# Attention for the later prompt tiles: query-major paired head outputs, normalisation moved after the value product, and a transpose back into the feature layout

A Trainium2 kernel in raw Bass, reviewed for correctness before it was run.

## The reference

~~~python
import math
import jax, jax.numpy as jnp
from jax import lax
import numpy as np
D_MODEL = 1024
BATCH = 1
SEQ = 512
DEPTH = 1
DEC_BATCH = 8
DEC_SEQ = 4
PAST_LEN = 1024
PAGE_SIZE = 128
D_MIX = D_MODEL
D_A = D_MIX // 4
G_A = 4
GD_A = D_A // G_A
CHUNK = 128
HEAD_DIM = 64
H_B = (D_MIX - D_A) // HEAD_DIM
D_B = H_B * HEAD_DIM
D_IN = 2 * D_A + 3 * D_B
DILATED = ((128, 1), (512, 4), (2048, 16))
WIN_MAX = max(w for w, _ in DILATED)
QBLK = 128
ROT_DIM = HEAD_DIM // 4
ROPE_THETA = 500000.0
PEER_HEADS = 8
N_KEYS = 128
N_EXPERTS = N_KEYS * N_KEYS
D_KEY = 256
DK_HALF = D_KEY // 2
TOPK = 16
TOK_BLK = 256
EPS = 1e-6
NEG = -1e30
kernel_name = "hybrid_gmlp_dilated_peer_step"
def rmsnorm(x, g):
    xf = x.astype(jnp.float32)
    y = xf * lax.rsqrt(jnp.mean(xf * xf, axis=-1, keepdims=True) + EPS)
    return y.astype(x.dtype) * g
def layernorm(x, g, b):
    xf = x.astype(jnp.float32)
    mu = jnp.mean(xf, axis=-1, keepdims=True)
    var = jnp.mean(jnp.square(xf - mu), axis=-1, keepdims=True)
    y = (xf - mu) * lax.rsqrt(var + EPS)
    return y.astype(x.dtype) * g + b
def rope_partial(x, pos):
    inv = ROPE_THETA ** (-jnp.arange(0, ROT_DIM, 2, dtype=jnp.float32) / ROT_DIM)
    ang = pos.astype(jnp.float32)[:, None] * inv[None, :]
    cos = jnp.cos(ang)[:, None, :]
    sin = jnp.sin(ang)[:, None, :]
    xr = x[..., :ROT_DIM].astype(jnp.float32)
    x1, x2 = xr[..., :ROT_DIM // 2], xr[..., ROT_DIM // 2:]
    rot = jnp.concatenate([x1 * cos - x2 * sin, x2 * cos + x1 * sin], axis=-1)
    return jnp.concatenate([rot.astype(x.dtype), x[..., ROT_DIM:]], axis=-1)
def mix_projection(h, w_in, ln_g, ln_b, pos):
    proj = h @ w_in
    lead = proj.shape[:-1]
    u = proj[..., :D_A]
    vn = layernorm(proj[..., D_A:2 * D_A], ln_g, ln_b)
    o = 2 * D_A
    q = proj[..., o:o + D_B].reshape(lead + (H_B, HEAD_DIM))
    k = proj[..., o + D_B:o + 2 * D_B].reshape(lead + (H_B, HEAD_DIM))
    v = proj[..., o + 2 * D_B:o + 3 * D_B].reshape(lead + (H_B, HEAD_DIM))
    q = rope_partial(q, pos) * (HEAD_DIM ** -0.5)
    k = rope_partial(k, pos)
    return u, vn, q, k, v
def gmlp_chunk_prompt(u, vn, w_s, b_s):
    B, S, _ = u.shape
    nc = S // CHUNK
    w = w_s * jnp.tril(jnp.ones((CHUNK, CHUNK), w_s.dtype))
    vr = vn.reshape(B, nc, CHUNK, G_A, GD_A)
    mixed = jnp.einsum('gij,bcjgd->bcigd', w, vr) + b_s.T[None, None, :, :, None]
    return u * mixed.reshape(B, S, D_A)
def gmlp_chunk_sample(u, vn, w_s, b_s):
    Bd, Sd, _ = u.shape
    w = (w_s * jnp.tril(jnp.ones((CHUNK, CHUNK), w_s.dtype)))[:, :Sd, :Sd]
    vr = vn.reshape(Bd, Sd, G_A, GD_A)
    mixed = jnp.einsum('gij,bjgd->bigd', w, vr) + b_s[:, :Sd].T[None, :, :, None]
    return u * mixed.reshape(Bd, Sd, D_A)
def dilated_branch_prompt(q, k, v, window, dil):
    B, S, H, HD = q.shape
    L = S // dil
    wn = window // dil
    nb = -(-L // QBLK)
    Lp = nb * QBLK
    def to_res(t):
        t = t.reshape(B, L, dil, H, HD).transpose(0, 2, 1, 3, 4)
        return jnp.pad(t, ((0, 0), (0, 0), (0, Lp - L), (0, 0), (0, 0)))
    def kblocks(t):
        t = jnp.pad(t, ((0, 0), (0, 0), (QBLK, 0), (0, 0), (0, 0)))
        t = t.reshape(B, dil, nb + 1, QBLK, H, HD)
        return jnp.concatenate([t[:, :, :-1], t[:, :, 1:]], axis=3)
    qb = to_res(q).reshape(B, dil, nb, QBLK, H, HD)
    kb = kblocks(to_res(k))
    vb = kblocks(to_res(v))
    s = jnp.einsum('brnqhd,brnkhd->brnhqk', qb, kb).astype(jnp.float32)
    qi = jnp.arange(QBLK)[None, :, None]
    kk = jnp.arange(2 * QBLK)[None, None, :]
    blk = jnp.arange(nb)[:, None, None]
    dist = QBLK + qi - kk
    key_idx = (blk - 1) * QBLK + kk
    valid = (dist >= 0) & (dist <= wn) & (key_idx >= 0)
    s = jnp.where(valid[None, None, :, None], s, NEG)
    m = jnp.max(s, axis=-1, keepdims=True)
    p = jnp.exp(s - m)
    den = jnp.sum(p, axis=-1)
    o = jnp.einsum('brnhqk,brnkhd->brnqhd', p.astype(v.dtype), vb)
    o = o / jnp.swapaxes(den, -1, -2)[..., None].astype(o.dtype)
    lse = m[..., 0] + jnp.log(den)
    o = o.reshape(B, dil, Lp, H, HD)[:, :, :L].transpose(0, 2, 1, 3, 4).reshape(B, S, H, HD)
    lse = jnp.swapaxes(lse, -1, -2).reshape(B, dil, Lp, H)[:, :, :L]
    lse = lse.transpose(0, 2, 1, 3).reshape(B, S, H)
    return o, lse
def dilated_branch_sample(q, k_all, v_all, window, dil, buf):
    Sd = q.shape[1]
    wn = window // dil
    idx = buf + jnp.arange(Sd)[:, None] - dil * jnp.arange(wn + 1)[None, :]
    valid = idx >= 0
    idc = jnp.clip(idx, 0, None)
    kg = k_all[:, idc]
    vg = v_all[:, idc]
    s = jnp.einsum('bqhd,bqkhd->bqhk', q, kg).astype(jnp.float32)
    s = jnp.where(valid[None, :, None, :], s, NEG)
    m = jnp.max(s, axis=-1, keepdims=True)
    p = jnp.exp(s - m)
    den = jnp.sum(p, axis=-1)
    o = jnp.einsum('bqhk,bqkhd->bqhd', p.astype(v_all.dtype), vg) / den[..., None].astype(v_all.dtype)
    lse = m[..., 0] + jnp.log(den)
    return o, lse
def combine_branches(outs, lses):
    alpha = jax.nn.softmax(jnp.stack(lses, axis=0), axis=0)
    o = jnp.sum(alpha[..., None].astype(outs[0].dtype) * jnp.stack(outs, axis=0), axis=0)
    return o.reshape(o.shape[:-2] + (D_B,))
def peer_ffn(x, w_q, sub_keys, u_tab, v_tab):
    lead = x.shape[:-1]
    xt = x.reshape(-1, D_MODEL)
    T = xt.shape[0]
    nblk = -(-T // TOK_BLK)
    xt = jnp.pad(xt, ((0, nblk * TOK_BLK - T), (0, 0))).reshape(nblk, TOK_BLK, D_MODEL)
    def block(xb):
        q = (xb @ w_q).reshape(TOK_BLK, PEER_HEADS, 2, DK_HALF)
        s = jnp.einsum('thcd,hcnd->thcn', q, sub_keys).astype(jnp.float32)
        s1, i1 = lax.top_k(s[:, :, 0], TOPK)
        s2, i2 = lax.top_k(s[:, :, 1], TOPK)
        cand = (s1[..., :, None] + s2[..., None, :]).reshape(TOK_BLK, PEER_HEADS, TOPK * TOPK)
        cid = (i1[..., :, None] * N_KEYS + i2[..., None, :]).reshape(TOK_BLK, PEER_HEADS, TOPK * TOPK)
        top_s, pos = lax.top_k(cand, TOPK)
        eid = jnp.take_along_axis(cid, pos, axis=-1)
        g = jax.nn.softmax(top_s, axis=-1).astype(xb.dtype)
        hid = jax.nn.gelu(jnp.einsum('thkd,td->thk', u_tab[eid], xb), approximate=False)
        return jnp.einsum('thk,thkd->td', g * hid, v_tab[eid])
    y = lax.map(block, xt).reshape(nblk * TOK_BLK, D_MODEL)[:T]
    return y.reshape(lead + (D_MODEL,))
def setup_inputs(seed: int = 0) -> dict:
    key = jax.random.key(seed)
    ks = jax.random.split(key, 20)
    buf = min(WIN_MAX, PAST_LEN)
    f32 = jnp.float32
    nrm = lambda k, shape, sc: jax.random.normal(k, shape, f32) * sc
    return {
        "x_prompt": nrm(ks[0], (BATCH, SEQ, D_MODEL), 1.0),
        "x_sample": nrm(ks[1], (DEC_BATCH, DEC_SEQ, D_MODEL), 1.0),
        "cache_k_win": nrm(ks[2], (DEPTH, DEC_BATCH, buf, H_B, HEAD_DIM), 1.0),
        "cache_v_win": nrm(ks[3], (DEPTH, DEC_BATCH, buf, H_B, HEAD_DIM), 1.0),
        "attn_norm": 1.0 + nrm(ks[4], (DEPTH, D_MODEL), 0.02),
        "w_in": nrm(ks[5], (DEPTH, D_MODEL, D_IN), D_MODEL ** -0.5),
        "ln_v_g": 1.0 + nrm(ks[6], (DEPTH, D_A), 0.02),
        "ln_v_b": nrm(ks[7], (DEPTH, D_A), 0.02),
        "w_s": nrm(ks[8], (DEPTH, G_A, CHUNK, CHUNK), CHUNK ** -0.5),
        "b_s": 1.0 + nrm(ks[9], (DEPTH, G_A, CHUNK), 0.1),
        "w_out": nrm(ks[10], (DEPTH, D_MIX, D_MODEL), D_MIX ** -0.5),
        "ffn_norm": 1.0 + nrm(ks[11], (DEPTH, D_MODEL), 0.02),
        "peer_w_q": nrm(ks[12], (DEPTH, D_MODEL, PEER_HEADS * D_KEY), D_MODEL ** -0.5),
        "peer_sub_keys": nrm(ks[13], (DEPTH, PEER_HEADS, 2, N_KEYS, DK_HALF), DK_HALF ** -0.5),
        "peer_u": nrm(ks[14], (DEPTH, N_EXPERTS, D_MODEL), D_MODEL ** -0.5),
        "peer_v": nrm(ks[15], (DEPTH, N_EXPERTS, D_MODEL), 0.25),
        "final_norm": 1.0 + nrm(ks[16], (D_MODEL,), 0.02),
    }
def reference(x_prompt, x_sample, cache_k_win, cache_v_win, attn_norm, w_in, ln_v_g, ln_v_b,
              w_s, b_s, w_out, ffn_norm, peer_w_q, peer_sub_keys, peer_u, peer_v, final_norm):
    S = x_prompt.shape[1]
    Sd = x_sample.shape[1]
    buf = cache_k_win.shape[2]
    buf_p = min(WIN_MAX, S)
    pos_p = jnp.arange(S)
    pos_s = PAST_LEN + jnp.arange(Sd)
    xp, xs = x_prompt, x_sample
    kp_list, vp_list, ks_list, vs_list, gv_list = [], [], [], [], []
    for l in range(DEPTH):
        h = rmsnorm(xp, attn_norm[l])
        u, vn, q, k, v = mix_projection(h, w_in[l], ln_v_g[l], ln_v_b[l], pos_p)
        a_out = gmlp_chunk_prompt(u, vn, w_s[l], b_s[l])
        res = [dilated_branch_prompt(q, k, v, w, r) for (w, r) in DILATED]
        b_out = combine_branches([o for o, _ in res], [s for _, s in res])
        xp = xp + jnp.concatenate([a_out, b_out], axis=-1) @ w_out[l]
        xp = xp + peer_ffn(rmsnorm(xp, ffn_norm[l]), peer_w_q[l], peer_sub_keys[l], peer_u[l], peer_v[l])
        kp_list.append(k[:, S - buf_p:])
        vp_list.append(v[:, S - buf_p:])
        h = rmsnorm(xs, attn_norm[l])
        u, vn, q, k, v = mix_projection(h, w_in[l], ln_v_g[l], ln_v_b[l], pos_s)
        a_out = gmlp_chunk_sample(u, vn, w_s[l], b_s[l])
        k_all = jnp.concatenate([cache_k_win[l].astype(k.dtype), k], axis=1)
        v_all = jnp.concatenate([cache_v_win[l].astype(v.dtype), v], axis=1)
        res = [dilated_branch_sample(q, k_all, v_all, w, r, buf) for (w, r) in DILATED]
        b_out = combine_branches([o for o, _ in res], [s for _, s in res])
        xs = xs + jnp.concatenate([a_out, b_out], axis=-1) @ w_out[l]
        xs = xs + peer_ffn(rmsnorm(xs, ffn_norm[l]), peer_w_q[l], peer_sub_keys[l], peer_u[l], peer_v[l])
        ks_list.append(k)
        vs_list.append(v)
        gv_list.append(vn)
    y_prompt = rmsnorm(xp, final_norm)
    y_sample = rmsnorm(xs, final_norm)
    k_win_prompt = jnp.stack(kp_list, axis=0)
    v_win_prompt = jnp.stack(vp_list, axis=0)
    k_win_sample_new = jnp.stack(ks_list, axis=0)
    v_win_sample_new = jnp.stack(vs_list, axis=0)
    gmlp_v_sample = jnp.stack(gv_list, axis=0)
    return (y_prompt, y_sample, k_win_prompt, v_win_prompt, k_win_sample_new, v_win_sample_new, gmlp_v_sample)
_drawn_inputs = setup_inputs
def setup_inputs(seed=0):
    import zlib
    import numpy as np
    out = dict(_drawn_inputs(seed))
    spreads = {}
    factors = {'attn_norm': 2.829,
     'ln_v_g': 19.484,
     'ln_v_b': 20.205,
     'ffn_norm': 9.695,
     'final_norm': 23.367}
    for name, (base, spread) in spreads.items():
        noise = np.random.default_rng([zlib.crc32(name.encode()), seed]).standard_normal(out[name].shape)
        drawn = base * np.exp(spread * noise) if base else spread * noise
        out[name] = __import__('jax').numpy.asarray(drawn.astype(out[name].dtype))
    for name, factor in factors.items():
        out[name] = (out[name] * factor).astype(out[name].dtype)
    return out
~~~

## The kernel before

This version passed the check below.

Parts that the change does not touch are left out, as marked.

~~~python
import math
from contextlib import ExitStack
import numpy as np
import concourse.bass as bass
from concourse import mybir
from concourse.alu_op_type import AluOpType as ALU
ACT = mybir.ActivationFunctionType
AX = mybir.AxisListType
F32 = mybir.dt.float32
U32 = mybir.dt.uint32
P = 128
D = 1024
KD = D // P
SEQ = 512
NB, NS = 8, 4
NSAMP = NB * NS
PAST = 1024
DA, DB, NH, HD = 256, 768, 12, 64
GA = 4
PAIRS = NH // 2
TOK = SEQ + NSAMP
TILES = [(t * P, P) for t in range(SEQ // P)] + [(SEQ, NSAMP)]
NT = len(TILES)
SAMP = NT - 1
HALF = DB // 2
CHUNKS = [("uv", 0, 2 * DA)] + [(n, 2 * DA + i * DB + j * HALF, HALF)
                                for i, n in enumerate("qkv") for j in range(2)]
BRANCHES = ((128, 1), (512, 4), (2048, 16))
NEG = -1e30
EPS = 1e-6
STRIDED = 128
NEAR = 512
CK = STRIDED + NEAR
NEWK = NSAMP
SROWS = NH * NS
SCOLS = CK + NEWK
CG, NCG = 32, 3
OUT_COLS = ((0, 192), (192, 384), (384, 512))
GROWS = SROWS // NCG
HEADS = 8
NKEYS = 128
TOPK = 16
SLOTS = HEADS * TOPK
UR, VR, XR = 6, 12, 6
DG = 4
RING = 3
GROUPS = P // NSAMP
LINKS = 12
STEPS = [HEADS] * (NT - 1) + [HEADS // GROUPS]
FIRST = [sum(STEPS[:t]) for t in range(NT)]
NSTEP = sum(STEPS)
DOTS_FIRST, DOTS_PROJ = 12, 75
ROUTE_PROJ = {1: 2, 7: 3, 13: 4, 20: 5}
ROUTE_ATT = {1: 6, 7: 7}
ROUTE_STEP = {g: [g + 2] for g in range(8, 24)} | {g: [2 * g - 22, 2 * g - 21] for g in range(24, 31)}
TOPS_ATT, EID_SAMPLE = 15, 5
JOBS_AHEAD = 3
def build(nc, x_p, x_s, k_cache, v_cache, gains, gain_cols, w_in, ln_gb, w_sT, b_sT, w_out, w_q, keysT, uv_tab,
# ... lines 59 to 61 left out
    with ctx:
        def sb(name, n, dt=F32):
            return ctx.enter_context(nc.sbuf_tensor(name, [P, n], dt))
        def sem(name):
            return ctx.enter_context(nc.semaphore(name))
# ... lines 67 to 80 left out
        PIECE = KD * 512
        w_o_half = [cut(area_w, (1 + i) * PIECE, KD // 2, D) for i in range(2)]
        WQ = KD * 2 * P
        wq_first = [cut(area_w, h * WQ, KD, 2 * P) for h in range(2 * RING)] + [cut(area_v, DB, KD, 2 * P), cut(area_x, 5 * HALF, KD, 2 * P)]
        kc = [cut(area_w, (1 + s) * PIECE, PAIRS, CK) for s in range(2)]
        VC_SPLIT = 3
# ... lines 87 to 104 left out
        xn_first = u_ring[UR - 1]
        featT = cut(area_t, 0, KD, TOK)
        x_tile = [x_first] + [cut(area_x, t * D, D) for t in range(1, NT)]
        SR = 4
        k_stage = [cut(area_x, (s if s < 2 else s + 3) * HALF, HALF) for s in range(2 * NT)]
        q_stage = [cut(area_x, s * HALF, HALF) for s in (2, 3, 4, 12, 9, 10, 11, 8)]
        rope_a, rope_b = [cut(area_v, NT * DB - 2 * 3 * 96 + s * 3 * 96, 3 * 96) for s in range(2)]
        q_stage_first = [cut(area_r, 2 * PAIRS * TOK + (UR - 1) * D + s * HALF, HALF) for s in range(2)]
        q_col_first = [cut(area_x, 2 * HALF + c * P, P) for c in range(2)]
        REST = TOK - P
        q_col_rest = [cut(area_x, c * REST, REST) for c in range(2)]
        score = [cut(area_x, s * SCOLS, SCOLS) for s in range(SR)]
        probT = [cut(area_x, SR * SCOLS + s * 512, 512) for s in range(2)]
        score_first = [cut(area_r, 2 * PAIRS * TOK + s * P, P) for s in range(SR)]
        probT_first = [cut(area_r, 2 * PAIRS * TOK + (SR + s) * P, P) for s in range(4)]
        probT_pair = [cut(area_r, 2 * PAIRS * TOK + (SR + 2 * s) * P, 2 * P) for s in range(2)]
        QB = PAIRS * CG
        q_blk = [cut(area_x, SR * SCOLS + 1024 + s * QB, QB) for s in range(2)]
        OROWS = (NCG - 1) * CG + GROWS
        o_stage = cut(area_x, SR * SCOLS + 1024 + 2 * QB, DB // NCG)
        v_tok = cut(area_v, 0, NT, DB)
        u_tok = cut(area_v, NT * DB, NT, DA)
        vn = cut(area_v, NT * (DB + DA), NT, DA)
        xn_tile = [xn_first] + [cut(area_v, (t - 1) * D, D) for t in range(1, NT)]
        y_junk = cut(area_v, NT * D, D)
        logc = cut(area_c, 0, 512)
        smask = cut(area_c, 512, CK)
        snew = cut(area_c, 1152, NB, NEWK)
        lngb = cut(area_c, 1408, 2, DA)
        w_s = cut(area_c, 1920, GA * P)
        tril = cut(area_c, 2432, P)
        rope_ab = cut(area_c, 2560, 2 * 192)
        rope = cut(area_c, 2944, NT * 32)
# ... lines 138 to 141 left out
        lnst = cut(area_c, 3288, NT * 8)
        wd = [cut(area_c, g * D, D) for g in range(3)] + [cut(area_v, (NT - 1) * D, D)]
        diag = [cut(area_c, s * P, P) for s in range(DG)]
        eye_samp = cut(area_c, D, NSAMP)
        w_col = cut(area_c, D + P, SLOTS)
        bent = cut(area_c, D + 2 * P, SLOTS)
        den = cut(area_v, (NT + 1) * D, NSTEP)
        eid_samp = cut(area_c, 3072, SLOTS)
        gate_samp = cut(area_c, 3200, SLOTS)
# ... lines 151 to 181 left out
        bank = [ctx.enter_context(nc.psum_tensor(f"bank{i}", [P, 2, 512], F32)) for i in range(4)]
# ... lines 183 to 196 left out
        kc_in, vc_in = [sem(f"kc_in{s}") for s in range(2)], [sem(f"vc_in{s}") for s in range(2)]
        k_out, v_out, y_out = sem("k_out"), sem("v_out"), sem("y_out")
        dv = sem("dv")
        eps_set, summed, ln_stats, ln_root = sem("eps_set"), sem("summed"), sem("ln_stats"), sem("ln_root")
        squared, h_ready, h_turned, hT_ready = sem("squared"), sem("h_ready"), sem("h_turned"), sem("hT_ready")
        proj_done, proj_read = sem("proj_done"), sem("proj_read")
        vn_ready = sem("vn_ready")
        roped, qk_turned, qkT_ready = sem("roped"), sem("qk_turned"), sem("qkT_ready")
        ws_ready, wsb_ready = sem("ws_ready"), sem("wsb_ready")
        mixed_done, gated, g_turned, gT_ready = sem("mixed_done"), sem("gated"), sem("g_turned"), sem("gT_ready")
        qb_ready, scored, masked, exped, summed_up, normed = (sem("qb_ready"), sem("scored"), sem("masked"), sem("exped"),
                                                              sem("summed_up"), sem("normed"))
        p_turned, pT_ready, pv_done, att_ready = sem("p_turned"), sem("pT_ready"), sem("pv_done"), sem("att_ready")
        o_copied, o_turned = sem("o_copied"), sem("o_turned")
        out_done, x2_ready, squared2, xn_ready = sem("out_done"), sem("x2_ready"), sem("squared2"), sem("xn_ready")
        xn_turned, xnT_ready = sem("xn_turned"), sem("xnT_ready")
        qz, wz = sem("qz"), sem("wz")
        q_done, q_copied = [sem(f"q_done{c}") for c in range(2)], [sem(f"q_copied{c}") for c in range(2)]
        s_done, s_ready = sem("s_done"), sem("s_ready")
        tops_exped = sem("tops_exped")
        u_landed = [sem(f"u_landed{s}") for s in range(UR)]
        v_landed = [sem(f"v_landed{s}") for s in range(VR)]
        x_landed = [sem(f"x_landed{s}") for s in range(XR)]
        x_free, hid_ready, bent_ready, col_ready, diag_ready = (sem("x_free"), sem("hid_ready"), sem("bent_ready"),
                                                                sem("col_ready"), sem("diag_ready"))
        head_exped, head_gated, summed_den = sem("head_exped"), sem("head_gated"), sem("summed_den")
        eye_ready, numbered = sem("eye_ready"), sem("numbered")
# ... lines 224 to 233 left out
        NC = len(CHUNKS)
        UNITS = [(c, 0) for c in range(NC)] + [(c, t) for c in range(NC) for t in range(1, NT)]
        QK = [(c, t) for c, t in UNITS if CHUNKS[c][0] in "qk"]
        qk_at = {u: i for i, u in enumerate(QK)}
        KS = [(c, t) for c, t in QK if CHUNKS[c][0] == "k"]
        k_at = {u: i for i, u in enumerate(KS)}
        NQ0 = 4
        MIX_AT = {0: 4} | {t: NC + 14 + 2 * (t - 1) for t in range(1, NT)}
        STATS_AT = {0: 0} | {t: NC + t - 1 for t in range(1, NT)}
        APPLY_AT = {t: STATS_AT[t] + (2 if t == 0 else 5) for t in range(NT)}
        ROTATE_AT, TURN_AT = {}, {}
# ... lines 245 to 255 left out
        def loads_through(m):
            return sum(piece(i) == piece(m) for i in range(m + 1))
        def units_through(m):
            return m + 1 if m < NC else NC + (NT - 1) * (m - NC + 1)
        ATT, GROUP = [], []
        for pr in range(PAIRS):
            GROUP.append([len(ATT), len(ATT) + 1])
            ATT += [(2 * pr, 0), (2 * pr + 1, 0)]
        NG0, NU0 = len(GROUP), len(ATT)
        n_pairs = PAIRS * (NT - 2)
        for i in range(n_pairs):
            pr, t = i // (NT - 2), 1 + i % (NT - 2)
            GROUP.append([len(ATT), len(ATT) + 1])
            ATT += [(2 * pr, t), (2 * pr + 1, t)]
            if i % 2 == 1 and i // 2 < NB:
                GROUP.append([len(ATT)])
                ATT.append(("s", i // 2))
        NG = len(GROUP)
        samp_at = {b: ATT.index(("s", b)) for b in range(NB)}
        samp_group = {b: GROUP.index([samp_at[b]]) for b in range(NB)}
        NORMED = [sum(ATT[i][0] != "s" for i in range(u + 1)) for u in range(len(ATT))]
        def grouped(t):
            return t == SAMP
        def span(u):
            return (P, (u[1] + 1) * P) if u[0] != "s" else (NCG * CG, SCOLS)
        def score_of(u):
            return score_first[u % SR] if u < NU0 else score[u % SR]
        def prob_of(u):
            return probT_first[u % 4] if u < NU0 else probT[u % 2]
        def score_psum(u, n):
            return half(u % 2)[:, 0:n] if ATT[u][0] != "s" else wide(0, n)
        U_OF = [SLOTS] * (NT - 1) + [SLOTS // GROUPS]
        U_END = [sum(U_OF[:t + 1]) for t in range(NT)]
        V_OF = [n for _, n in TILES]
        X_END = [U_END[t] - U_END[0] for t in range(NT)]
        def x_slot(i):
            return (i + 1) % XR
        BY_DVE = [h * TOPK + j for h in range(HEADS - JOBS_AHEAD) for j in (4, 5, 9, 10)]
        def by_pe(i):
            return i - sum(d < i for d in BY_DVE)
        def tile_of(i):
            return next(t for t in range(NT) if i < U_END[t])
        N_ITER = NG - NG0 + 3
        ROOM = [1 if t == SAMP else {"uv": 10, "q": 6, "k": 6, "v": 8}[CHUNKS[c][0]] for c, t in UNITS[NC:]]
        def dots_by_unit(u):
            return DOTS_FIRST + (DOTS_PROJ - DOTS_FIRST) * sum(ROOM[:u - NC + 1]) // sum(ROOM)
        def dots_in_group(i, j):
            if not NG0 <= i < NG:
# ... lines 304 to 309 left out
        JOBS = [(h, [0]) for h in range(HEADS)] + [(h, list(range(1, NT))) for h in range(HEADS)]
        SCORED = [(t, h) for h, ts in JOBS for t in ts]
# ... lines 312 to 331 left out
        N_FIRST, N_CONST = 7, 1 + 2 * NB + 1 + 2
        H_BANK = {0: 2, 1: 0, 2: 0, 3: 0, 4: 0}
        SQUARE_AT = {3: (1,), 4: (2,), 5: (3, 4)}
        NORM_AT = {3: 1, 4: 2, 5: 3, 6: 4}
        @block.sync
        def _(sp):
# ... lines 338 to 414 left out
            for t, (a, n) in enumerate(TILES):
                dst, a = (v_p, a) if t < SAMP else (v_s, 0)
                sp.dma_start(dst[a:a + n, :], v_tok[0:n, t, :]).then_inc(v_out, 16)
            sp.wait_ge(vn_ready, NT)
            sp.dma_start(gv_s, vn[0:NSAMP, SAMP, :]).then_inc(v_out, 16)
            sp.wait_ge(v_out, 16 * (NT + 1))
            sp.wait_ge(g_turned, NT)
            sp.wait_ge(roped, len(QK))
            load_vc(1)
            for b in range(NB):
# ... lines 425 to 429 left out
                else:
                    sp.wait_ge(route_link, HEADS * LINKS)
                    for h in range(3):
                        load_wq(wq_ring[h], h, wq_again[h])
                sp.wait_ge(pv_done, samp_at[b] + 1)
                if b + 2 < NB:
                    load_vc(b + 2)
                elif b == NB - 2:
                    load_w_o_cols(1)
            sp.wait_ge(pv_done, len(ATT))
            sp.wait_ge(qb_ready, NB)
            sp.wait_ge(o_turned, NB)
# ... lines 442 to 455 left out
            sp.wait_ge(k_out, 16 * 2 * NT)
            sp.wait_ge(v_out, 16 * (NT + 1))
        @block.tensor
        def _(pe):
            pe.wait_ge(ident_in, 16)
            def turn(out, src, n):
                return pe.transpose(out, src, ident[0:n, 0:n])
            def keep_clock(n):
# ... lines 464 to 536 left out
            def scores(u):
                unit = ATT[u]
                sample = unit[0] == "s"
                if u >= 1 and (sample or ATT[u - 1][0] == "s"):
                    pe.wait_ge(masked, u)
                elif u >= 2:
                    pe.wait_ge(masked, u - 1)
                if not sample:
                    h, t = unit
                    r0, pr = HD * (h % 2), h // 2
                    n = (t + 1) * P
                    mm = pe.matmul(score_psum(u, n), qT[r0:r0 + HD, pr, t * P:(t + 1) * P], kT[r0:r0 + HD, pr, 0:n],
                                   start=True, stop=True)
                else:
# ... lines 551 to 555 left out
                    pe.wait_ge(kc_in[b % 2], 16 * (b // 2 + 1))
                    for lo, hi, src in ((0, 512, kc[b % 2][:, :, 0:512]), (512, CK, kc[b % 2][:, :, 512:CK]),
                                        (CK, SCOLS, kT[:, :, SEQ:TOK])):
                        for i in range(2):
                            for g in range(NCG):
                                pr = 2 * g + i
                                mm = pe.matmul(wide(0, D)[CG * g:CG * g + CG, lo:hi],
                                               q_blk[b % 2][:, pr * CG:(pr + 1) * CG],
                                               src[:, pr, :], start=(i == 0), stop=(i == 1))
                mm.then_inc(scored, 1)
            def turn_probs(u):
                r, n = span(ATT[u])
                if ATT[u][0] != "s":
                    pe.wait_ge(normed, NORMED[u])
                else:
                    pe.wait_ge(exped, u + 1)
                if u >= 2:
                    pe.wait_ge(pT_ready, u - 1)
                for j, a in enumerate(range(0, n, P)):
                    w = min(P, n - a)
                    if ATT[u][0] != "s":
                        mm = turn(half(4 + u % 2)[0:w, j * r:(j + 1) * r], score_of(u)[0:r, a:a + w], r)
                    else:
                        rows = ident[0:r, 0:r].rearrange("p (g w) -> p g w", w=CG)[:, :, 0:GROWS]
                        out = half(4 + u % 2)[0:w, j * SROWS:(j + 1) * SROWS].rearrange("p (g w) -> p g w", w=GROWS)
                        mm = pe.matmul(out, score_of(u)[0:r, a:a + w], rows, start=True, stop=True)
                mm.then_inc(p_turned, 1)
            def outputs(us):
                for u in us:
                    pe.wait_ge(pT_ready, u + 1)
                    if u >= 2:
                        pe.wait_ge(att_ready, u - 1)
                u, unit, out = us[0], ATT[us[0]], half(6 + us[0] % 2)
                if unit[0] != "s":
                    t = unit[1]
                    for j in range(t + 1):
                        for u in us:
                            h = ATT[u][0]
                            r0 = HD * (h % 2)
                            mm = pe.matmul(half(6 + u % 2)[r0:r0 + HD, 0:P], v_tok[:, j, h * HD:(h + 1) * HD],
                                           prob_of(u)[:, j * P:(j + 1) * P], start=(j == 0), stop=(j == t))
                            if j == t and u == us[0]:
                                mm.then_inc(pv_done, 1)
                else:
                    b = unit[1]
                    pe.wait_ge(vc_in[b % 2], 16 * (1 + b % 2) * (b // 2 + 1))
                    for j in range(CK // P + 1):
                        new = j == CK // P
                        nk = NEWK if new else P
                        if new:
                            v = v_tok[0:NEWK, SAMP]
                        elif b % 2 == 0:
                            v = vc_even[:, j]
                        else:
                            v = vc_odd[j // VC_SPLIT][:, j % VC_SPLIT]
                        for g in range(NCG):
                            rows = CG if g < NCG - 1 else GROWS
                            a = j * SROWS + g * GROWS
                            mm = pe.matmul(out[CG * g:CG * g + rows, 0:DB // NCG], prob_of(u)[0:nk, a:a + rows],
                                           v[:, g * (DB // NCG):(g + 1) * (DB // NCG)], start=(j == 0), stop=new)
                mm.then_inc(pv_done, 1)
            def turn_outputs(u):
                pe.wait_ge(o_copied, ATT[u][1] + 1)
                for c in range(2):
                    mm = turn(half(6 + u % 2)[:, c * OROWS:(c + 1) * OROWS], o_stage[0:OROWS, c * P:(c + 1) * P], OROWS)
                mm.then_inc(o_turned, 1)
            def attend(lo, hi):
                def group(i):
                    return GROUP[i] if lo <= i < hi else []
                for i in range(lo, hi + 3):
                    for u in group(i):
                        scores(u)
                    for u in group(i - 3):
                        if ATT[u][0] == "s":
                            turn_outputs(u)
                    for u in group(i - 1):
                        turn_probs(u)
                    if group(i - 2):
                        outputs(group(i - 2))
            def turn_pair(g):
                pe.wait_ge(normed, 2 * g + 2)
                if g >= 2:
                    pe.wait_ge(pT_ready, 2 * (g - 1))
                for j, u in enumerate(GROUP[g]):
                    turn(half(4 + g % 2)[:, j * P:(j + 1) * P], score_of(u)[:, 0:P], P).then_inc(p_turned, 1)
            def output_pair(g):
                pe.wait_ge(pT_ready, 2 * g + 2)
                if g >= 2:
                    pe.wait_ge(att_ready, 2 * (g - 1))
                for j, u in enumerate(GROUP[g]):
                    h = ATT[u][0]
                    pe.matmul(half(6 + g % 2)[HD * j:HD * j + HD, 0:P], v_tok[:, 0, h * HD:(h + 1) * HD],
                              prob_of(u), start=True, stop=True).then_inc(pv_done, 1)
            def project_first(k):
                m = KD // 2
                if k % m == 0:
                    pe.wait_ge(w_out_in[k // m], 16)
                if k >= 2:
                    pe.wait_ge(att_ready, 2 * (k - 1))
                for c in range(2):
                    mm = pe.matmul(half(2 + c), featT[:, k, 0:P], w_o_half[k // m][:, k % m, c * 512:(c + 1) * 512],
                                   start=(k == 0), stop=(k == KD - 1))
                    if k == KD - 1:
# ... lines 659 to 749 left out
            def turn_eid():
                pe.wait_ge(eidx_ready, HEADS)
                turn(half(0)[:, 0:P], eidx[:], P).then_inc(eid_turned, 1)
            def turn_weights():
                pe.wait_ge(w_ready, 1)
                turn(half(7)[:, 0:P], hid[0], P).then_inc(w_turned, 1)
            def start_sum(t):
                n = TILES[t][1]
# ... lines 758 to 826 left out
            attend(NG0, NG)
            pe.wait_ge(att_ready, len(ATT))
            pe.wait_ge(w_out_again[0], 16)
            project_out(1, 0)
# ... lines 831 to 867 left out
        def _(act):
            def copy(out, src, scale=1.0):
                return nc.scalar.activation(out, src, ACT.Copy, scale=scale)
            ssq, rms, rstd, rstd_q = small[:, 0:8], small[:, 8:16], small[:, 16:24], small[:, 16 + NT:17 + NT]
# ... lines 872 to 892 left out
            def copy_qkT(i):
# ... lines 894 to 898 left out
                src = half(4 + i % 2)[:, 0:3 * P].rearrange("p (k n) -> p k n", k=3)[:, :, 0:n]
                copy(dst[:, b:b + 3, a:a + n], src).then_inc(qkT_ready, 1)
            def read_projection(u):
                c, t = UNITS[u]
# ... lines 903 to 907 left out
                if kind == "uv":
                    copy(u_tok[0:n, t, :], ps[0:n, 0:DA], unit)
                    raw = ps[CG:CG + n, 0:DA] if grouped(t) else ps[0:n, DA:2 * DA]
                    copy(vn[0:n, t, :], raw, unit).then_inc(proj_read, 1)
                    return
                if kind == "v":
# ... lines 914 to 929 left out
            def root_ln(t):
                n = TILES[t][1]
                st = lnst[0:n, 8 * t:8 * t + 8]
                act.wait_ge(ln_stats, t + 1)
                nc.scalar.activation(st[:, 5:6], st[:, 7:8], ACT.Sqrt, bias=eps[0:n, :]).then_inc(ln_root, 1)
            def copy_gT(t):
                a, n = TILES[t]
                act.wait_ge(g_turned, t + 1)
                src = half(6 + t % 2)[:, 0:2 * P].rearrange("p (k n) -> p k n", k=2)[:, :, 0:n]
                copy(featT[:, 0:2, a:a + n], src).then_inc(gT_ready, 1)
            def exps(u):
                r, n = span(ATT[u])
                act.wait_ge(masked, u + 1)
                st = att[:, 4 * (u % (2 * SR)):4 * (u % (2 * SR)) + 4]
                nc.scalar.activation(score_of(u)[0:r, 0:n], score_of(u)[0:r, 0:n], ACT.Exp, bias=st[0:r, 0:1],
                                     scale=-1.0, accum_out=st[0:r, 2:3]).then_inc(exped, 1)
            def copy_pT(u):
                r, n = span(ATT[u])
                act.wait_ge(p_turned, u + 1)
                if u >= 2:
                    act.wait_ge(pv_done, u - 1)
                if ATT[u][0] != "s":
                    copy(prob_of(u)[:, 0:n], half(4 + u % 2)[:, 0:n]).then_inc(pT_ready, 1)
                else:
                    m = CK // P * SROWS
                    copy(prob_of(u)[:, 0:m], half(4 + u % 2)[:, 0:m])
                    copy(prob_of(u)[0:NEWK, m:m + SROWS], half(4 + u % 2)[0:NEWK, m:m + SROWS]).then_inc(pT_ready, 1)
            def sample_queries(b):
                if b >= 2:
                    act.wait_ge(scored, samp_at[b - 2] + 1)
                for i in range(2):
                    for s in range(2):
                        c = i * 2 * NS + s * NS
                        dst = q_blk[b % 2].rearrange("p (r w) -> p r w", w=CG)[HD * s:HD * s + HD, i::2, c:c + NS]
                        ins = copy(dst, qT[HD * s:HD * s + HD, i::2, SEQ + NS * b:SEQ + NS * b + NS])
                ins.then_inc(qb_ready, 1)
            def attend(lo, hi):
                def group(i):
                    return GROUP[i] if lo <= i < hi else []
                for i in range(lo, hi + 3):
                    for u in group(i - 3):
                        if ATT[u][0] == "s":
                            store_sample(u)
                    for u in group(i):
                        exps(u)
                    for u in group(i - 1):
                        copy_pT(u)
                    for u in group(i - 2):
                        if ATT[u][0] != "s":
                            store_heads(u)
                        else:
                            stage_sample(u)
                    for u in group(i):
                        if ATT[u][0] == "s" and ATT[u][1] + 2 < NB:
                            sample_queries(ATT[u][1] + 2)
                    if i - NG0 == TOPS_ATT:
                        exp_tops(0)
            def copy_pair(g):
                act.wait_ge(p_turned, 2 * g + 2)
                if g >= 2:
                    act.wait_ge(pv_done, 2 * (g - 1))
                copy(probT_pair[g % 2], half(4 + g % 2)[:, 0:2 * P]).then_inc(pT_ready, 2)
            def store_pair(g):
                act.wait_ge(pv_done, 2 * g + 2)
                copy(featT[:, 2 + g, 0:P], half(6 + g % 2)[:, 0:P]).then_inc(att_ready, 2)
            def attend_first():
                for i in range(NG0 + 2):
                    if i < NG0:
                        for u in GROUP[i]:
                            exps(u)
                    if 1 <= i <= NG0:
                        copy_pair(i - 1)
                    if i >= 2:
                        store_pair(i - 2)
            def stage_sample(u):
                act.wait_ge(pv_done, u + 1)
                act.wait_ge(summed_up, u + 1)
                nc.scalar.activation(o_stage[0:OROWS, :], half(6 + u % 2)[0:OROWS, 0:DB // NCG], ACT.Copy,
                                     scale=att[0:OROWS, 4 * (u % (2 * SR)) + 3:4 * (u % (2 * SR)) + 4]).then_inc(o_copied, 1)
            def store_sample(u):
                b = ATT[u][1]
                act.wait_ge(o_turned, b + 1)
                for g in range(NCG):
                    for s in range(2):
                        a = g * CG + s * NS
                        w = OROWS + 2 * NS
                        src = half(6 + u % 2)[HD * s:HD * s + HD, a:a + 2 * w].rearrange("p (r w) -> p r w", w=w)
                        ins = copy(featT[HD * s:HD * s + HD, 2 + 2 * g:4 + 2 * g,
                                         SEQ + NS * b:SEQ + NS * b + NS], src[:, :, 0:NS])
                ins.then_inc(att_ready, 1)
            def store_heads(u):
                h, t = ATT[u]
                r0 = HD * (h % 2)
                act.wait_ge(pv_done, u + 1)
                copy(featT[r0:r0 + HD, 2 + h // 2, t * P:(t + 1) * P],
                     half(6 + u % 2)[r0:r0 + HD, 0:P]).then_inc(att_ready, 1)
            def square_x2(t):
                n = TILES[t][1]
                act.wait_ge(x2_ready, 2 * t + 2)
                if t == 0:
                    act.wait_ge(qk_turned, 2)
                nc.scalar.activation(xn_tile[t][0:n, :], x_tile[t][0:n, :], ACT.Square,
                                     accum_out=ssq[0:n, t:t + 1]).then_inc(summed, 1)
                root(t, summed, NT + t, squared2)
            def copy_xnT(t):
                a, n = TILES[t]
                for i in range(2):
                    act.wait_ge(xn_turned, 2 * t + i + 1)
                    src = half(6 + i).rearrange("p (k n) -> p k n", k=4)[:, :, 0:n]
                    copy(featT[:, 4 * i:4 * i + 4, a:a + n], src).then_inc(xnT_ready, 1)
            def copy_q(i):
                for c in range(2):
                    copy_half_q(i, c)
            def copy_half_q(i, c):
# ... lines 1044 to 1047 left out
                dst = q_col_first[c] if i < HEADS else q_col_rest[c][:, 0:n]
                copy(dst, half(4 + c)[:, 0:n]).then_inc(q_copied[c], 1)
            def copy_s(i):
                h, ts = JOBS[i]
                for t in ts:
                    k = score_at[t, h]
                    act.wait_ge(s_done, k + 1)
                    scale = rstd[:, 0:1] if t == 0 else 1.0
                    copy(s_of(t, h), half(6 + k % 2)[0:TILES[t][1], 0:2 * NKEYS], scale).then_inc(s_ready, 1)
            def read_out(t):
                n = TILES[t][1]
# ... lines 1059 to 1081 left out
            def weigh_slot(t, j):
# ... lines 1083 to 1091 left out
                act.wait_ge(bent_ready, i + 1)
                copy(w_col[:, j:j + 1], g, bent[:, j:j + 1]).then_inc(col_ready, 1)
                if i in BY_DVE:
                    return
                if by_pe(i) >= DG:
                    act.wait_ge(x_free, by_pe(i) - DG + 1)
                act.wait_ge(col_ready, i + 1)
                copy(diag[by_pe(i) % DG][:, 0:TILES[t][1]], eye, w_col[:, j:j + 1]).then_inc(diag_ready, 1)
            def read_sum(t):
                n = TILES[t][1]
                if t == 0:
                    act.wait_ge(v_free, VR + V_OF[0])
                else:
                    act.wait_ge(x_free, by_pe(X_END[t]))
                    act.wait_ge(rest_added, 1)
                copy(x_tile[t][0:n, :], acc[0:n].rearrange("p a b -> p (a b)")).then_inc(acc_read, 1)
            def square_y(t):
                n = TILES[t][1]
# ... lines 1110 to 1151 left out
                if u < len(UNITS):
                    read_projection(u)
                for t in range(1, NT):
                    if u == STATS_AT[t] + 4:
                        root_ln(t)
                for i in TURN_AT.get(u, ()):
                    copy_qkT(i)
            for t in range(1, NT):
                copy_gT(t)
            def clear(g):
                copy(wd[g].rearrange("p (a b) -> p a b", a=KD), ident[:].unsqueeze(1).to_broadcast([P, KD, P]), 0.0).then_inc(wz, 1)
            act.wait_ge(qz, 2)
            act.wait_ge(qkT_ready, len(QK))
            sample_queries(0)
            sample_queries(1)
            attend(NG0, NG)
            gelu()
            act.wait_ge(pv_done, len(ATT))
            act.wait_ge(v_out, 16 * (NT + 1))
            act.wait_ge(masked, len(ATT))
            for g in range(GROUPS):
                clear(g)
            copy_weights()
            for t in range(1, NT + 1):
                if t < NT:
# ... lines 1177 to 1188 left out
            for g in range(GROUPS):
                ins = copy(eye_samp[CG * g:CG * (g + 1), :], ident[CG * g:CG * (g + 1), CG * g:CG * (g + 1)])
            ins.then_inc(eye_ready, 1)
            for t in range(1, NT):
# ... lines 1193 to 1211 left out
        def _(dve):
# ... lines 1213 to 1227 left out
            def invert_first():
                dve.wait_ge(squared, 1)
                then(vec.reciprocal(rstd[:, 0:1], rms[:, 0:1]))
                vec.tensor_scalar(rstd_q, rstd[:, 0:1], HD ** -0.5, None, ALU.mult).then_inc(h_ready, 1)
            def set_x_first():
                dve.wait_ge(squared2, 1)
# ... lines 1234 to 1238 left out
            def ln_sums(t):
# ... lines 1240 to 1242 left out
                then(vec.bn_stats(st[:, 0:6], vn[0:n, t, :]))
                vec.bn_aggr(st[:, 6:8], st[:, 0:6]).then_inc(ln_stats, 1)
            def ln_apply(t):
                n = TILES[t][1]
# ... lines 1247 to 1288 left out
            def mask_max(u):
# ... lines 1290 to 1292 left out
                r, n = span(unit)
                st = att[:, 4 * (u % (2 * SR)):4 * (u % (2 * SR)) + 4]
                dve.wait_ge(scored, u + 1)
                if u >= SR:
                    dve.wait_ge(p_turned, u - SR + 1)
                def negated(out, scores, counts, least):
                    return vec.tensor_tensor_reduce(out=out, in0=scores, in1=counts, scale=-1.0, scalar=3e38,
                                                    op0=ALU.add, op1=ALU.min, accum_out=least)
                if unit[0] != "s":
                    negated(score_of(u)[:, 0:n], score_psum(u, n), logc[:, 512 - n:512], st[:, 0:1]).then_inc(masked, 1)
                else:
                    b = unit[1]
                    negated(score_of(u)[0:r, 0:CK], wide(0, CK)[0:r], smask[0:r, :], st[0:r, 1:2])
                    then(negated(score_of(u)[0:r, CK:n], wide(0, n)[0:r, CK:n], snew[0:r, b, :], st[0:r, 3:4]))
                    vec.tensor_tensor(st[0:r, 0:1], st[0:r, 1:2], st[0:r, 3:4], ALU.min).then_inc(masked, 1)
            def normalise(u):
                r, n = span(ATT[u])
                st = att[:, 4 * (u % (2 * SR)):4 * (u % (2 * SR)) + 4]
                dve.wait_ge(exped, u + 1)
                vec.reciprocal(st[0:r, 3:4], st[0:r, 2:3]).then_inc(summed_up, 1)
                if ATT[u][0] == "s":
                    return
                dve.wait_ge(summed_up, u + 1)
                vec.tensor_scalar(score_of(u)[0:r, 0:n], score_of(u)[0:r, 0:n], st[0:r, 3:4], None,
                                  ALU.mult).then_inc(normed, 1)
            def attend(lo, hi, between):
                def group(i):
                    return GROUP[i] if lo <= i < hi else []
                for i in range(lo, hi + 3):
                    for u in group(i):
                        mask_max(u)
                    between(i, 0)
                    for u in group(i):
                        normalise(u)
                    between(i, 1)
# ... lines 1328 to 1589 left out
            dots_to(SLOTS)
            dve.wait_ge(pv_done, len(ATT))
            dve.sem_inc(v_free, VR)
            weights()
# ... lines 1594 to 1625 left out
        def _(pool):
# ... lines 1627 to 1664 left out
            def gather_both(t, j):
# ... lines 1666 to 1670 left out
                else:
                    if i - XR in BY_DVE:
                        pool.wait_ge(x_added, BY_DVE.index(i - XR) + 1)
                    else:
                        pool.wait_ge(x_free, by_pe(i - XR) + 1)
# ... lines 1676 to 1687 left out
def shape_tables():
# ... lines 1689 to 1696 left out
    q = np.tile(np.arange(NS), NCG * CG // NS)
# ... lines 1698 to 1700 left out
    pos = np.concatenate([np.arange(SEQ), PAST + np.tile(np.arange(NS), NB)]).astype(np.float32)
# ... lines 1702 to 1706 left out
    iota = np.tile(np.arange(TOPK, dtype=np.float32), (P, 1))
# ... lines 1708 to 1712 left out
def kernel(x_prompt, x_sample, cache_k_win, cache_v_win, attn_norm, w_in, ln_v_g, ln_v_b, w_s, b_s, w_out,
# ... lines 1714 to 1737 left out
    for name, a in arrays.items():
        a = np.ascontiguousarray(a)
        feeds["in_" + name] = a
        aps[name] = nc.dram_tensor("in_" + name, a.shape, mybir.dt.from_np(a.dtype), kind="ExternalInput").ap()
    for name, shape in outs.items():
        aps[name] = nc.dram_tensor("out_" + name, shape, F32, kind="ExternalOutput").ap()
# ... lines 1744 to 1750 left out
~~~

## The change

For the prompt tiles after the first, both heads of a pair now produce their value product as [query, head dim] in one PSUM half. The probability blocks are the stationary operand and 64 value columns stream past them. The softmax division leaves VectorE's full-width pass over the scores and becomes a per-partition scale while ScalarE stages the pair into `o_pair`. One PE transpose then turns the pair, and a single 128-partition copy writes both heads into `featT`. This shortens the VectorE work per unit and lets PE turn the probabilities as soon as they are exponentiated.

~~~diff
--- before.py
+++ after.py
@@ -121,8 +121,9 @@
         QB = PAIRS * CG
         q_blk = [cut(area_x, SR * SCOLS + 1024 + s * QB, QB) for s in range(2)]
         OROWS = (NCG - 1) * CG + GROWS
         o_stage = cut(area_x, SR * SCOLS + 1024 + 2 * QB, DB // NCG)
+        o_pair = cut(area_v, (NT + 1) * D + 2 * 32, P)
         v_tok = cut(area_v, 0, NT, DB)
         u_tok = cut(area_v, NT * DB, NT, DA)
         vn = cut(area_v, NT * (DB + DA), NT, DA)
         xn_tile = [xn_first] + [cut(area_v, (t - 1) * D, D) for t in range(1, NT)]
@@ -207,8 +208,9 @@
         qb_ready, scored, masked, exped, summed_up, normed = (sem("qb_ready"), sem("scored"), sem("masked"), sem("exped"),
                                                               sem("summed_up"), sem("normed"))
         p_turned, pT_ready, pv_done, att_ready = sem("p_turned"), sem("pT_ready"), sem("pv_done"), sem("att_ready")
         o_copied, o_turned = sem("o_copied"), sem("o_turned")
+        pair_staged, pair_turned = sem("pair_staged"), sem("pair_turned")
         out_done, x2_ready, squared2, xn_ready = sem("out_done"), sem("x2_ready"), sem("squared2"), sem("xn_ready")
         xn_turned, xnT_ready = sem("xn_turned"), sem("xnT_ready")
         qz, wz = sem("qz"), sem("wz")
         q_done, q_copied = [sem(f"q_done{c}") for c in range(2)], [sem(f"q_copied{c}") for c in range(2)]
@@ -272,9 +274,9 @@
                 ATT.append(("s", i // 2))
         NG = len(GROUP)
         samp_at = {b: ATT.index(("s", b)) for b in range(NB)}
         samp_group = {b: GROUP.index([samp_at[b]]) for b in range(NB)}
-        NORMED = [sum(ATT[i][0] != "s" for i in range(u + 1)) for u in range(len(ATT))]
+        PAIR_GROUP = [i for i in range(NG0, NG) if len(GROUP[i]) == 2]
         def grouped(t):
             return t == SAMP
         def span(u):
             return (P, (u[1] + 1) * P) if u[0] != "s" else (NCG * CG, SCOLS)
@@ -564,12 +566,9 @@
                                                src[:, pr, :], start=(i == 0), stop=(i == 1))
                 mm.then_inc(scored, 1)
             def turn_probs(u):
                 r, n = span(ATT[u])
-                if ATT[u][0] != "s":
-                    pe.wait_ge(normed, NORMED[u])
-                else:
-                    pe.wait_ge(exped, u + 1)
+                pe.wait_ge(exped, u + 1)
                 if u >= 2:
                     pe.wait_ge(pT_ready, u - 1)
                 for j, a in enumerate(range(0, n, P)):
                     w = min(P, n - a)
@@ -579,24 +578,22 @@
                         rows = ident[0:r, 0:r].rearrange("p (g w) -> p g w", w=CG)[:, :, 0:GROWS]
                         out = half(4 + u % 2)[0:w, j * SROWS:(j + 1) * SROWS].rearrange("p (g w) -> p g w", w=GROWS)
                         mm = pe.matmul(out, score_of(u)[0:r, a:a + w], rows, start=True, stop=True)
                 mm.then_inc(p_turned, 1)
-            def outputs(us):
-                for u in us:
-                    pe.wait_ge(pT_ready, u + 1)
-                    if u >= 2:
-                        pe.wait_ge(att_ready, u - 1)
+            def outputs(i):
+                us = GROUP[i]
+                pe.wait_ge(pT_ready, us[-1] + 1)
+                pe.wait_ge(att_ready, GROUP[i - 1][0])
                 u, unit, out = us[0], ATT[us[0]], half(6 + us[0] % 2)
                 if unit[0] != "s":
                     t = unit[1]
-                    for j in range(t + 1):
-                        for u in us:
-                            h = ATT[u][0]
-                            r0 = HD * (h % 2)
-                            mm = pe.matmul(half(6 + u % 2)[r0:r0 + HD, 0:P], v_tok[:, j, h * HD:(h + 1) * HD],
-                                           prob_of(u)[:, j * P:(j + 1) * P], start=(j == 0), stop=(j == t))
-                            if j == t and u == us[0]:
-                                mm.then_inc(pv_done, 1)
+                    for c, u in enumerate(us):
+                        h = ATT[u][0]
+                        for j in range(t + 1):
+                            mm = pe.matmul(out[:, c * HD:(c + 1) * HD], prob_of(u)[:, j * P:(j + 1) * P],
+                                           v_tok[:, j, h * HD:(h + 1) * HD], start=(j == 0), stop=(j == t))
+                        if c == 0:
+                            mm.then_inc(pv_done, 1)
                 else:
                     b = unit[1]
                     pe.wait_ge(vc_in[b % 2], 16 * (1 + b % 2) * (b // 2 + 1))
                     for j in range(CK // P + 1):
@@ -618,21 +615,26 @@
                 pe.wait_ge(o_copied, ATT[u][1] + 1)
                 for c in range(2):
                     mm = turn(half(6 + u % 2)[:, c * OROWS:(c + 1) * OROWS], o_stage[0:OROWS, c * P:(c + 1) * P], OROWS)
                 mm.then_inc(o_turned, 1)
+            def turn_pair_out(i):
+                pe.wait_ge(pair_staged, PAIR_GROUP.index(i) + 1)
+                pe.wait_ge(att_ready, GROUP[i][0])
+                turn(half(6 + GROUP[i][1] % 2)[:, 0:P], o_pair, P).then_inc(pair_turned, 1)
             def attend(lo, hi):
                 def group(i):
                     return GROUP[i] if lo <= i < hi else []
                 for i in range(lo, hi + 3):
                     for u in group(i):
                         scores(u)
-                    for u in group(i - 3):
-                        if ATT[u][0] == "s":
-                            turn_outputs(u)
+                    if i - 3 in PAIR_GROUP:
+                        turn_pair_out(i - 3)
+                    elif group(i - 3):
+                        turn_outputs(GROUP[i - 3][0])
                     for u in group(i - 1):
                         turn_probs(u)
                     if group(i - 2):
-                        outputs(group(i - 2))
+                        outputs(i - 2)
             def turn_pair(g):
                 pe.wait_ge(normed, 2 * g + 2)
                 if g >= 2:
                     pe.wait_ge(pT_ready, 2 * (g - 1))
@@ -966,20 +968,20 @@
             def attend(lo, hi):
                 def group(i):
                     return GROUP[i] if lo <= i < hi else []
                 for i in range(lo, hi + 3):
-                    for u in group(i - 3):
-                        if ATT[u][0] == "s":
-                            store_sample(u)
+                    if i - 3 in PAIR_GROUP:
+                        store_pair_out(i - 3)
+                    elif group(i - 3):
+                        store_sample(GROUP[i - 3][0])
                     for u in group(i):
                         exps(u)
                     for u in group(i - 1):
                         copy_pT(u)
-                    for u in group(i - 2):
-                        if ATT[u][0] != "s":
-                            store_heads(u)
-                        else:
-                            stage_sample(u)
+                    if i - 2 in PAIR_GROUP:
+                        stage_pair(i - 2)
+                    elif group(i - 2):
+                        stage_sample(GROUP[i - 2][0])
                     for u in group(i):
                         if ATT[u][0] == "s" and ATT[u][1] + 2 < NB:
                             sample_queries(ATT[u][1] + 2)
                     if i - NG0 == TOPS_ATT:
@@ -1016,14 +1018,20 @@
                         src = half(6 + u % 2)[HD * s:HD * s + HD, a:a + 2 * w].rearrange("p (r w) -> p r w", w=w)
                         ins = copy(featT[HD * s:HD * s + HD, 2 + 2 * g:4 + 2 * g,
                                          SEQ + NS * b:SEQ + NS * b + NS], src[:, :, 0:NS])
                 ins.then_inc(att_ready, 1)
-            def store_heads(u):
-                h, t = ATT[u]
-                r0 = HD * (h % 2)
-                act.wait_ge(pv_done, u + 1)
-                copy(featT[r0:r0 + HD, 2 + h // 2, t * P:(t + 1) * P],
-                     half(6 + u % 2)[r0:r0 + HD, 0:P]).then_inc(att_ready, 1)
+            def stage_pair(i):
+                for c, u in enumerate(GROUP[i]):
+                    act.wait_ge(pv_done, u + 1)
+                    act.wait_ge(summed_up, u + 1)
+                    st = att[:, 4 * (u % (2 * SR)):4 * (u % (2 * SR)) + 4]
+                    ins = nc.scalar.activation(o_pair[:, c * HD:(c + 1) * HD], half(6 + GROUP[i][0] % 2)[:, c * HD:(c + 1) * HD],
+                                               ACT.Copy, scale=st[:, 3:4])
+                ins.then_inc(pair_staged, 1)
+            def store_pair_out(i):
+                h, t = ATT[GROUP[i][0]]
+                act.wait_ge(pair_turned, PAIR_GROUP.index(i) + 1)
+                copy(featT[:, 2 + h // 2, t * P:(t + 1) * P], half(6 + GROUP[i][1] % 2)[:, 0:P]).then_inc(att_ready, 2)
             def square_x2(t):
                 n = TILES[t][1]
                 act.wait_ge(x2_ready, 2 * t + 2)
                 if t == 0:
@@ -1160,8 +1168,9 @@
                 copy_gT(t)
             def clear(g):
                 copy(wd[g].rearrange("p (a b) -> p a b", a=KD), ident[:].unsqueeze(1).to_broadcast([P, KD, P]), 0.0).then_inc(wz, 1)
             act.wait_ge(qz, 2)
+            act.wait_ge(v_out, 16 * (NT + 1))
             act.wait_ge(qkT_ready, len(QK))
             sample_queries(0)
             sample_queries(1)
             attend(NG0, NG)
@@ -1309,9 +1318,9 @@
                 r, n = span(ATT[u])
                 st = att[:, 4 * (u % (2 * SR)):4 * (u % (2 * SR)) + 4]
                 dve.wait_ge(exped, u + 1)
                 vec.reciprocal(st[0:r, 3:4], st[0:r, 2:3]).then_inc(summed_up, 1)
-                if ATT[u][0] == "s":
+                if u >= NU0:
                     return
                 dve.wait_ge(summed_up, u + 1)
                 vec.tensor_scalar(score_of(u)[0:r, 0:n], score_of(u)[0:r, 0:n], st[0:r, 3:4], None,
                                   ALU.mult).then_inc(normed, 1)
~~~

## The check

The check is the build for the chip, then a run in the instruction-level simulator with its race detector on. The run must end, and the outputs must be finite and agree with the reference within bounds. The ways it can end:

A. it passes
B. a data race: two accesses to the same memory (SBUF, PSUM or DRAM) that nothing orders, a PSUM bank conflict among them
C. a semaphore race: a wait that different increments can meet, or an increment or clear that is not ordered with a wait and can change what the wait sees
D. deadlock or hang: instructions wait on each other for ever, whether the build finds the cycle, the simulator stops, or the run times out
E. NaN or inf turns up in an output or on the way
F. wrong values: finite, but they differ from the reference by more than the check allows
G. a read of memory that was never written or still holds another tile's data, or an access out of bounds
H. the build refuses the kernel: no space, an operand or instruction that the hardware rules do not allow, or a check of the builder such as low-precision accumulation
I. the chip stops the program with an error

## The review, before the run

**Counts.** NG0=6, NU0=12, NG=32 and len(ATT)=56, laid out as pair, pair, sample, repeating. `att_ready` ends at 12 + 18·2 + 8 = 56, which matches the final wait. `pv_done` still rises once per unit, in unit order. `pair_staged` and `pair_turned` each have one producer and rise once per entry of `PAIR_GROUP`.

**Layout.** `probT` block j is [keys, queries], so `matmul(out[:, c*HD:(c+1)*HD], prob_of(u)[...], v_tok[...])` gives [query, 64]. After the transpose, row c·64+d is head 2·pr+c, which is what `featT[:, 2 + h // 2, ...]` held before. Scaling by `st[:, 3:4]` after the product is the same arithmetic.

**Written-bits.** Both heads share one 2 KiB bank. The heads now run one after the other, so head 1's `start` clears bits only after head 0's group is complete. Safe.

**`o_pair`.** Its columns are 6208..6336 of `area_v`, inside `vn[SAMP]` (6144..6400) and past `den` (6144..6178).
- The `gv_s` store is covered by the new `act.wait_ge(v_out, 16 * (NT + 1))`.
- The mixing reads are covered by `copy_gT`'s `g_turned` waits.
- `vc_odd` is not shown. Three 768-column blocks from 3840 would end exactly at 6144, so it seems clear.
- Reuse is ordered: `store_pair_out(i)` waits `pair_turned` before `stage_pair(i+1)` writes.

**Halves 6 and 7 between groups.**
- After a pair (a, a+1), the next group writes the same half a%2. PE has already run `turn_pair_out`, which waits `pair_staged`.
- The transpose goes to the other half and waits `att_ready >= GROUP[i][0]`, so every earlier group has been stored.
- Pair after sample and sample after pair both work out.

**`att` statistics.** `stage_pair` reads `st[3]` of u, and that slot returns at u+8. `mask_max(u+8)` waits `p_turned >= u+5`. PE issues that turn after `turn_pair_out` of u's group, which waited `pair_staged`. Safe.

**Score slots.** Turning after `exped` is enough, because VectorE no longer rewrites scores for u ≥ 12. `normed` stops at 12, and the only waits shown need at most 12.

**Deadlock.** PE iteration k needs ACT's stage from iteration k−1. ACT's store in iteration k needs PE's transpose, which follows only `scores(k)`. No cycle found.

**Least trusted: `stage_pair` against the second head's matmuls.** PE increments `pv_done` after head 0 (`if c == 0: mm.then_inc(pv_done, 1)`). It then goes straight on to write columns 64:128 of the same half.

ACT's loop waits `pv_done >= u + 1` separately for each head, so at c=0 it needs only head 0. It then reads `half(6 + GROUP[i][0] % 2)[:, 0:64]`. The columns are disjoint, but the bank and all four quadrants are the same. Before the change the two heads had separate halves, so the early increment was harmless.

An earlier ACT wait could hide this, so each case needs checking:
- **Next group is a pair:** `copy_pT(a+3)` has already waited `pv_done >= a+2`, so both heads are finished.
- **Next group is a sample:** `copy_pT(a+2)` waits only `pv_done >= a+1`, which is head 0. This covers eight pairs, for example units 14 and 15 before sample 16. The sample's two probability copies may delay the read in time, but they order nothing.
- **Last pair (units 54 and 55, t=3):** no `copy_pT` follows. ACT can start reading as soon as head 0 ends, while four fp32 matmuls of head 1 still write the bank.

`summed_up` comes from VectorE and says nothing about head 1. The Trainium skill's PSUM page says a TensorE write and a ScalarE read in one bank and quadrant collide even at disjoint columns, and that the guard should be by bank and quadrant. Waiting for `GROUP[i][-1] + 1` before the first read would close it. If the detector compares only byte ranges, the values are right and the version passes.

Chances: A 0.29, B 0.61, C 0.01, D 0.03, E 0.01, F 0.02, G 0.01, H 0.02, I 0.00

Forecast: B

## The result

The version failed with a data race.

~~~text
PsumBankConflict: PSUM bank conflict (core 0): Activation READ(bank3) and the earlier PE WRITE(bank3) both use PSUM bank 6, partitions 0-31, and nothing orders them: the earlier instruction is PE instruction #781 and engine Activation is only synchronized with PE instructions through #778. Two engines may not access one 2048-byte PSUM bank within the same 32-partition quadrant at the same time, reads included and whether or not their bytes overlap (here partitions 0-127 on PE and 0-127 on Activation): the bank is one single-ported RAM per partition and the hardware does not arbitrate. On trn2 the NEFF runs to completion and NRT reports TRAINIUM_NC_ERROR_TYPE_PSUM_COLLISION (NRT_EXEC_COMPLETED_WITH_ERR, code 1004), a colliding read can return corrupted data and a colliding Activation or DVE write is mostly dropped; measured for every pairing of a PE write, an Activation read or write and a DVE read or write in one block, clean across quadrants and across banks. Order the two with a semaphore wait, or put them on different banks. (neuron-cc's scheduler fences such pairs, in a pass concourse does not run; Tile serializes the accesses to each PSUM bank.)
Prior Instruction I-1234 :  PE Matmult out=[dt.float32@bank3_set+64:[[1024, 128], [1, 64]]] in=[dt.float32@area_v_set+1600:[[6400, 128], [1, 64]], dt.float32@area_x_set+3456:[[5120, 128], [1, 128]]] start_tensor_calc=False stop_tensor_calc=True tile_size=(128, 128) tile_position=(0, 0)  update:S[pv_done]++1
Current Instruction I-4836 : ACT Activation wait:S[summed_up]>=15 out=[dt.float32@area_v_set+6208:[[6400, 128], [1, 64]]] in=[dt.float32@bank3_set:[[1024, 128], [1, 64]], 0, dt.float32@att_set+27:[[32, 128], [1, 1]], 0] func=ActivationFunctionType.Copy 
~~~

## The repair

A later version passed the same check. Against the failing version:

~~~diff
--- before.py
+++ after.py
@@ -1014,20 +1014,20 @@
                 for g in range(NCG):
                     for s in range(2):
                         a = g * CG + s * NS
                         w = OROWS + 2 * NS
                         src = half(6 + u % 2)[HD * s:HD * s + HD, a:a + 2 * w].rearrange("p (r w) -> p r w", w=w)
                         ins = copy(featT[HD * s:HD * s + HD, 2 + 2 * g:4 + 2 * g,
                                          SEQ + NS * b:SEQ + NS * b + NS], src[:, :, 0:NS])
                 ins.then_inc(att_ready, 1)
             def stage_pair(i):
+                act.wait_ge(pv_done, GROUP[i][1] + 1)
                 for c, u in enumerate(GROUP[i]):
-                    act.wait_ge(pv_done, u + 1)
                     act.wait_ge(summed_up, u + 1)
                     st = att[:, 4 * (u % (2 * SR)):4 * (u % (2 * SR)) + 4]
                     ins = nc.scalar.activation(o_pair[:, c * HD:(c + 1) * HD], half(6 + GROUP[i][0] % 2)[:, c * HD:(c + 1) * HD],
                                                ACT.Copy, scale=st[:, 3:4])
                 ins.then_inc(pair_staged, 1)
             def store_pair_out(i):
                 h, t = ATT[GROUP[i][0]]
                 act.wait_ge(pair_turned, PAIR_GROUP.index(i) + 1)
                 copy(featT[:, 2 + h // 2, t * P:(t + 1) * P], half(6 + GROUP[i][1] % 2)[:, 0:P]).then_inc(att_ready, 2)
~~~

## Why

**The lines.** `outputs(i)` places both heads of a pair in one PSUM half, `out = half(6 + us[0] % 2)`, at columns `c * HD:(c + 1) * HD`. It raises `pv_done` once after head 0 (`if c == 0: mm.then_inc(pv_done, 1)`) and once at the end of the group, on head 1's last matmul. `stage_pair` waits `act.wait_ge(pv_done, u + 1)` inside its loop over the heads. The wait before the first ACT read of the bank therefore covers only head 0, and unless an earlier ACT wait covers head 1, PE may still be writing head 1 in that bank.

**Decoding the message.**
- The ACT instruction reads `bank3_set` at column 0 and writes `area_v_set+6208`, so it is the c = 0 copy into `o_pair`.
- Its scale is `att_set+27` = 4·(14 % 8) + 3 and its wait is `S[summed_up]>=15`. Both give u = 14.
- The PE matmul writes `bank3_set+64`, so c = 1.
- Its stationary operand is `area_x_set+3456` = 2688 + 512 + 256. That is `probT[1]`, block j = 2.
- Its moving operand is `area_v_set+1600` = 2·768 + 64, so token tile 2, head 1.
- With `stop_tensor_calc=True`, t = 2. This is the last matmul of unit 15 = (1, 2).

**Order of events.** Units 14 and 15 are `GROUP[7]`. Head 0's third matmul raises `pv_done` to 15. Three matmuls of head 1 follow, and #781 is the last of them, so #778 fits head 0's last. ACT's wait for `pv_done` ≥ 15 reaches only that far, which is what "only synchronized with PE instructions through #778" says. `summed_up` is raised by VectorE and orders nothing about head 1.

**Why the first pair did not trip.** Units 12 and 13 are staged after `copy_pT(14)` and `copy_pT(15)` in the same ACT iteration. `copy_pT(15)` waits `pv_done` ≥ 14, which covers both heads. Units 14 and 15 are followed by sample unit 16. There `copy_pT(16)` waits only `pv_done` ≥ 15, which is again head 0.

By the same count, all eight pairs that precede a sample are exposed. So is the last pair, units 54 and 55, which no `copy_pT` follows. The run stopped at the first report and does not show the others.

**Before the change.** Each head wrote its own half, `half(6 + u % 2)`, and `store_heads(u)` waited for that unit alone. The early increment was then harmless. Putting both heads in one half made the per-unit guard too narrow.

**The repair.** `act.wait_ge(pv_done, GROUP[i][1] + 1)` now stands before the loop. That value is reached only by the increment on head 1's last matmul, so no PE write of the pair remains when either copy reads the bank. Dropping the per-head wait only tidies, since the new one implies both.

This is a real ordering and not a silenced check. The next PE write to that half was already held back, because `turn_pair_out` waits `pair_staged` before the next group's `outputs`. The `summed_up` waits stay because each head's scale needs them, and they have nothing to do with the conflict. `o_pair`, the transpose, `store_pair_out` and the extra `v_out` wait are unchanged in the version that passed.

**Not settled.** The runs do not show how often the two accesses would overlap in time, or whether any value came out wrong. The early increment after head 0 remains in `outputs`. Whether any other wait shown still needs it was not tried (not run).

## On a chip

It can do harm on a chip: the Trainium skill's page "PSUM — Partial Sum Buffer" records that a TensorE write meeting a ScalarE read in one bank and quadrant raises an error with status 1004, even at disjoint columns, and that colliding readers mostly get wrong data. The copy of head 0 into `o_pair` could then be wrong. Nothing shown measures whether this kernel's accesses would actually coincide.

## The review in hindsight

The review was right in letter, place and mechanism. It decided the case by refusing to stop at disjoint columns: "The columns are disjoint, but the bank and all four quadrants are the same."

It then asked whether an earlier ACT wait hides the gap, separately for a following pair, a following sample and the last pair. That count gave "units 14 and 15 before sample 16", which is the pair the tool reported. It also explains why units 12 and 13 did not trip first. The fix it named, waiting for `GROUP[i][-1] + 1` before the first read, is the wait that the repair adds.

One reservation proved unneeded: "If the detector compares only byte ranges, the values are right and the version passes." The tool checks by bank and 32-partition quadrant, "whether or not their bytes overlap". On a chip the clause about right values can fail where the accesses meet in time, because the PSUM page it cited says a colliding read mostly returns wrong data.

## What to carry to other kernels

When a change packs two results into one PSUM bank that used to have a bank each, check every semaphore wait that released one result while the other was still being written. Guard a PSUM read by bank and quadrant: wait for every earlier access by another engine to that bank and quadrant, reads included, not just the writes into the columns being read, and check that the next such access waits for the read. A neighbouring wait may cover the gap on some trips only, so work out each kind of following group and the end of the loop, not just the first trip.
